# A change to a kernel

A Trainium2 kernel in raw Bass. Each change is traced through the code before it is run; then its result is given, and at the end why.

## The inputs

From the reference program:

~~~python
D_MODEL = 1024
BATCH = 1
SEQ = 512
DEPTH = 1
HEAD_DIM = 64
Q_BLOCK = 128
NSA_Q_HEADS = 8
NSA_KV_GROUPS = 2
NSA_HPG = NSA_Q_HEADS // NSA_KV_GROUPS
CMP_BLOCK = 32
CMP_STRIDE = 16
CMP_HIDDEN = 4 * HEAD_DIM
SLC_BLOCK = 64
N_SELECT = 16
N_LOCAL_FORCED = 2
WIN = 512
DIL_PATTERNS = ((128, 1), (512, 4), (2048, 16))
DIL_HPG = 4
DIL_HEADS = DIL_HPG * len(DIL_PATTERNS)
REL_BUCKETS = 32
REL_MAX_DIST = 2048
N_HEADS_TOTAL = NSA_Q_HEADS + DIL_HEADS
D_FF = 2816
EPS = 1e-6
NEG = -1e30
BIG = 1e30
NSA_Q_W = NSA_Q_HEADS * HEAD_DIM
NSA_KV_W = NSA_KV_GROUPS * HEAD_DIM
DIL_W = DIL_HEADS * HEAD_DIM
PROJ_WIDTHS = (NSA_Q_W, NSA_KV_W, NSA_KV_W, NSA_KV_W, NSA_KV_W, NSA_KV_W, NSA_KV_W,
               3 * NSA_Q_HEADS, DIL_W, DIL_W, DIL_W, D_MODEL, D_MODEL)
PROJ_WIDTH = sum(PROJ_WIDTHS)
BRANCH_A_W = NSA_Q_W
BRANCH_B_W = DIL_HPG * HEAD_DIM
kernel_name = "hybrid_nsa_dilated_macaron_block"
_drawn_inputs = setup_inputs
def setup_inputs(seed: int = 0) -> dict:
    key = jax.random.key(seed)
    ks = jax.random.split(key, 24)
    def w(k, shape, fan_in):
        return jax.random.normal(k, shape, jnp.float32) * fan_in ** -0.5
    def gain(k):
        return 1.0 + 0.05 * jax.random.normal(k, (DEPTH, D_MODEL), jnp.float32)
    L = DEPTH
    return {
        "x": jax.random.normal(ks[0], (BATCH, SEQ, D_MODEL), jnp.float32),
        "ffn1_norm_pre": gain(ks[1]),
        "ffn1_w_gu": w(ks[2], (L, D_MODEL, 2 * D_FF), D_MODEL),
        "ffn1_w_down": w(ks[3], (L, D_FF, D_MODEL), D_FF),
        "ffn1_norm_post": gain(ks[4]),
        "mix_norm_pre": gain(ks[5]),
        "w_in": w(ks[6], (L, D_MODEL, PROJ_WIDTH), D_MODEL),
        "cmp_pos_k": 0.1 * jax.random.normal(ks[7], (L, CMP_BLOCK, HEAD_DIM), jnp.float32),
        "cmp_w1_k": w(ks[8], (L, CMP_BLOCK * HEAD_DIM, CMP_HIDDEN), CMP_BLOCK * HEAD_DIM),
        "cmp_w2_k": w(ks[9], (L, CMP_HIDDEN, HEAD_DIM), CMP_HIDDEN),
        "cmp_pos_v": 0.1 * jax.random.normal(ks[10], (L, CMP_BLOCK, HEAD_DIM), jnp.float32),
        "cmp_w1_v": w(ks[11], (L, CMP_BLOCK * HEAD_DIM, CMP_HIDDEN), CMP_BLOCK * HEAD_DIM),
        "cmp_w2_v": w(ks[12], (L, CMP_HIDDEN, HEAD_DIM), CMP_HIDDEN),
        "w_branch_nsa": w(ks[13], (L, BRANCH_A_W, D_MODEL), BRANCH_A_W),
        "w_branch_dil": w(ks[14], (L, BRANCH_B_W, D_MODEL), BRANCH_B_W),
        "w_out": w(ks[15], (L, D_MODEL, D_MODEL), D_MODEL),
        "mix_norm_post": gain(ks[16]),
        "ffn2_norm_pre": gain(ks[17]),
        "ffn2_w_gu": w(ks[18], (L, D_MODEL, 2 * D_FF), D_MODEL),
        "ffn2_w_down": w(ks[19], (L, D_FF, D_MODEL), D_FF),
        "ffn2_norm_post": gain(ks[20]),
        "rel_bias": 0.1 * jax.random.normal(ks[21], (REL_BUCKETS, N_HEADS_TOTAL), jnp.float32),
    }
def setup_inputs(seed=0):
    import zlib
    import numpy as np
    out = dict(_drawn_inputs(seed))
    spreads = {}
    factors = {'cmp_pos_k': 5.941, 'ffn2_norm_post': 3.745}
    for name, (base, spread) in spreads.items():
        noise = np.random.default_rng([zlib.crc32(name.encode()), seed]).standard_normal(out[name].shape)
        drawn = base * np.exp(spread * noise) if base else spread * noise
        out[name] = __import__('jax').numpy.asarray(drawn.astype(out[name].dtype))
    for name, factor in factors.items():
        out[name] = (out[name] * factor).astype(out[name].dtype)
    return out
~~~

## The kernel

This version passes the check below. Parts that the changes do not touch are left out, as marked.

~~~python
import math
import concourse.bass as bass
import numpy as np
from concourse import mybir
F32 = mybir.dt.float32
F32R = mybir.dt.float32r
ALU = mybir.AluOpType
ACT = mybir.ActivationFunctionType
AX_X = mybir.AxisListType.X
P = 128
S, D, F = 512, 1024, 2816
NT = S // P
KD = D // P
KF = F // P
HD = 64
NSA_H, NSA_G, HPG = 8, 2, 4
DIL_H, SLOTS = 12, 4
CB, CS = 32, 16
NCMP = (S - CB) // CS + 1
CPAD = 32
BUCKETS, MAX_DIST = 32, 2048
EPS = 1e-6
SCALE = HD ** -0.5
MASKED = 1e30
BIGGEST = 3e38
QN = 0
KCMP, VCMP, KSLC, VSLC, KWIN, VWIN = (NSA_H * HD + i * NSA_G * HD for i in range(6))
GN = NSA_H * HD + 6 * NSA_G * HD
QD = GN + 3 * NSA_H
KDL = QD + DIL_H * HD
VDL = KDL + DIL_H * HD
GA = VDL + DIL_H * HD
GB = GA + D
DIL_KEYS = 2 * P
NSA_W = 640
CMP_W = 1024
D0_W = 384
D12_W = 256
NSA_AT, CMP_AT = 0, NSA_W
# ... lines 40 to 42 left out
TAB_W = D2_AT + D12_W
assert TAB_W == 5 * S
BIAS_PARTS = ((0, 1), (2, 3, 4))
BIAS_BANKS = (4, 5, 6, 4, 5)
CMP_ZERO = CB - 1 + CS * (CPAD - 1)
W = 2048
UP, DOWN = KF, KF // 2
FFN1 = 0
PROJ = FFN1 + UP + DOWN
NPROJ, NV, NCOMP = 10, 4, 4
MIX = PROJ + NPROJ
GATE = MIX + NV + NCOMP
NGATE = 8
BDIL = GATE + NGATE
BNSA = BDIL + 1
OUT = BNSA + 2
FFN2 = OUT + 4
STEPS = FFN2 + UP + DOWN
PAIR_PROJ = UP
PAIR_GATE = PAIR_PROJ + NV
PAIR_FFN2 = PAIR_GATE + NGATE
def bucket(d):
    d = np.maximum(d, 0)
    exact = BUCKETS // 2
    large = exact + (np.log(np.maximum(d, exact).astype(np.float32) / np.float32(exact))
                     / np.float32(math.log(MAX_DIST / exact)) * (BUCKETS - exact)).astype(np.int32)
    return np.where(d < exact, d, np.minimum(large, BUCKETS - 1))
# ... lines 70 to 103 left out
def place(row):
    kind, _, t, _ = row
    return (t // 2 * 2 if t % 2 else 4 + t // 2) + (kind == "w") * (1 if t % 2 else 2)
def layer_kernel(nc, x, g1_pre, w1_gu, w1_down, g1_post, gm_pre, w_in, pos_k, cw1_k, cw2_k,
                 pos_v, cw1_v, cw2_v, w_bn, w_bd, w_out, gm_post, g2_pre, w2_gu, w2_down, g2_post,
                 rel, onehot, out):
    DIL, CMP, NSA = units()
    NDU, NNU = len(DIL), len(NSA)
    N0 = NDU + NT
    K = 1024
    ARENA = 207 * K
    base = (nc.sbuf_base + 31) // 32 * 32
    nc.alloc_sbuf_tensor("arena", [P, ARENA], mybir.dt.uint8)
    def at(name, offset, shape, dt=F32):
        return nc.alloc_sbuf_tensor_at(name, [P] + shape, dt, offset=base + offset)
# ... lines 119 to 124 left out
    R = 96 * K
    Y = R + 88 * K
    SM = Y + 16 * K
# ... lines 128 to 146 left out
    v_all = at("v_all", R + 40 * K, [NT, D])
# ... lines 148 to 161 left out
    vb_lo = at("vb_lo", R + 76 * K, [16, 64], F32R)
    blk = at("blk", R + 80 * K, [16, 64])
    kb_hi = at("kb_hi", R + 84 * K, [16, 64], F32R)
    kb_lo = at("kb_lo", R + 88 * K, [16, 64], F32R)
    pair_k = at("pair_k", R + 92 * K, [NSA_G, S])
    pair_v = at("pair_v", R + 96 * K, [NSA_G, S])
    hid_row = at("hid_row", R + 80 * K, [2, 2, P])
    gates_row = at("gates_row", R + 96 * K, [S])
    vc_diag = at("vc_diag", R + 100 * K + 128, [NSA_G, HPG * HD])
    gates = at("gates", R + 102 * K + 128, [NT, NSA_H, 3])
    f_nsa = at("f_nsa", R + 102 * K + 512, [2, 8])
    f_c = at("f_c", R + 102 * K + 640, [NT, 8])
    nm_c = at("nm_c", R + 102 * K + 768, [2, 8])
# ... lines 175 to 189 left out
    o = [SM]
    def small(name, shape, dt=F32):
        t = at(name, o[0], shape, dt)
        o[0] += (4 * int(np.prod(shape)) + 31) // 32 * 32
        assert o[0] <= ARENA
        return t
    sq = small("sq", [S])
    acc = small("acc", [S])
    rb = at("rb", SM, [S])
# ... lines 199 to 201 left out
    ones = small("ones", [P])
# ... lines 203 to 205 left out
    rstd = small("rstd", [NT])
# ... lines 207 to 209 left out
    stat_d = small("stat_d", [16])
    c_p = small("c_p", [4, 2, SLOTS])
    c_n = small("c_n", [NT, 2, SLOTS])
    valid = small("valid", [1])
    warm = small("warm", [1])
    x_ss = small("x_ss", [NT])
    rstd_s = small("rstd_s", [4])
    kc_pad = small("kc_pad", [2 * NSA_G, CPAD])
    ps = nc.alloc_psum_tensor("ps", [P, 8, S], F32)
    vec_dram = nc.dram_tensor("bias_by_distance", [20, TAB_W], F32, kind="Internal").ap()
    rep_n = nc.dram_tensor("bias_rows_sparse", [P, NSA_H, NSA_W], F32, kind="Internal").ap()
    rep_d0 = nc.dram_tensor("bias_rows_dense", [P, SLOTS, D0_W], F32, kind="Internal").ap()
    rep_d1 = nc.dram_tensor("bias_rows_strided4", [P, SLOTS, D12_W], F32, kind="Internal").ap()
    rep_d2 = nc.dram_tensor("bias_rows_strided16", [P, SLOTS, D12_W], F32, kind="Internal").ap()
    rep_c = nc.dram_tensor("bias_rows_compressed", [CPAD, NSA_H, CMP_W], F32, kind="Internal").ap()
    st_dram = nc.dram_tensor("dilated_stats", [S, 16], F32, kind="Internal").ap()
    c_dram = nc.dram_tensor("dilated_weights", [S, 8], F32, kind="Internal").ap()
    sem = lambda name: nc.alloc_semaphore(name)
    raw_loaded = [sem("raw_loaded0"), sem("raw_loaded1")]
    hi_half, g1_loaded = sem("hi_half"), sem("g1_loaded")
    xfT_done, xf_copied, y_copied, o_ready = sem("xfT_done"), sem("xf_copied"), sem("y_copied"), sem("o_ready")
    g_scaled, up_scaled, x_summed = sem("g_scaled"), sem("up_scaled"), sem("x_summed")
# ... lines 232 to 236 left out
    xT_done = sem("xT_done")
    act_read, dve_read = sem("act_read"), sem("dve_read")
    h_ready, hhi_ready, hlo_ready = sem("h_ready"), sem("hhi_ready"), sem("hlo_ready")
    y_done, y_squared, y_summed = sem("y_done"), sem("y_squared"), sem("y_summed")
    ss_done, sd_ready, rstd_ready, rb_ready = sem("ss_done"), sem("sd_ready"), sem("rstd_ready"), sem("rb_ready")
    x_scaled, x_new, x_new_pool, x_squared = sem("x_scaled"), sem("x_new"), sem("x_new_pool"), sem("x_squared")
    xhi_ready, xlo_ready, gates_scaled, gn_scaled, rstd_s_done = (
        sem("xhi_ready"), sem("xlo_ready"), sem("gates_scaled"), sem("gn_scaled"), sem("rstd_s_done"))
    rstd_s_ready = sem("rstd_s_ready")
    oT_done, out_stored = sem("oT_done"), sem("out_stored")
    biases_loaded, bias_n_loaded, cmp_loaded = sem("biases_loaded"), sem("bias_n_loaded"), sem("cmp_loaded")
    wg_loaded, wg_hi_ready, wg_lo_ready = sem("wg_loaded"), sem("wg_hi_ready"), sem("wg_lo_ready")
    gn_done, gates_ready = sem("gn_done"), sem("gates_ready")
    pairs_loaded, blk_ready, bhi_ready, blo_ready = [sem("pair_k_loaded"), sem("pair_v_loaded")], sem("blk_ready"), sem("bhi_ready"), sem("blo_ready")
    hid_ready, c2_done, kc_ready = sem("hid_ready"), sem("c2_done"), sem("kc_ready")
    hidT_done, hidT_ready, g_row_ready, gT_done = sem("hidT_done"), sem("hidT_ready"), sem("g_row_ready"), sem("gT_done")
    s_done, s_biased, p_ready, pT_done, pT_ready, o_read = (
        sem("s_done"), sem("s_biased"), sem("p_ready"), sem("pT_done"), sem("pT_ready"), sem("o_read"))
    yc_ready = sem("yc_ready")
    stats_stored, stats_loaded, e_in, e_ready, c_ready, c_stored, c_loaded = (
        sem("stats_stored"), sem("stats_loaded"), sem("e_in"), sem("e_ready"), sem("c_ready"), sem("c_stored"), sem("c_loaded"))
    w2_loaded = sem("w2_loaded")
    cT_gains = sem("gains_transposed")
    gains_ready = sem("gains_ready")
    o_nsa_read = sem("o_nsa_read")
    pv_done = sem("pv_done")
    odil_scaled, ydT_done, yd_summed, ydhi_ready, ydlo_ready = (
        sem("odil_scaled"), sem("ydT_done"), sem("yd_summed"), sem("ydhi_ready"), sem("ydlo_ready"))
    y_nsa_ready, ynT_done, ynhi_ready, ynlo_ready = sem("y_nsa_ready"), sem("ynT_done"), sem("ynhi_ready"), sem("ynlo_ready")
# ... lines 266 to 271 left out
    MODES = ((0, 0), (0, 1), (1, 0))
# ... lines 273 to 275 left out
    def stat_dil(row):
        _, j, t, _ = row
        g, slot = j // SLOTS, j % SLOTS
        if g == 0:
            return st_0[:, t, 0, slot:slot + 1], st_0[:, t, 1, slot:slot + 1]
        return (st_p[:, t, 2 * (g - 1), slot:slot + 1], st_p[:, t, 2 * (g - 1) + 1, slot:slot + 1])
    def stat_nsa(turn):
        def of(row):
            i = 8 * (turn % 2) + place(row)
            return stat_m[:, i:i + 1], stat_d[:, i:i + 1]
        return of
    def stats_of(u):
        return stat_dil if u < NDU else stat_nsa((u - N0) // 5)
    def paired_views(dst, c):
        out = []
        for h in range(2):
            to = dst[:, c % 2, :].rearrange("p (k h g d) -> p k h g d", h=2, g=2, d=HD)[:, :, h]
            of = ring_raw[:, c % 2, :].rearrange("p (k g h d) -> p k g h d", h=2, g=2, d=HD)[:, :, :, h]
            out.append((to, of))
        return out
    def y_event(p, m):
        if p == 1:
            return (w_used, OUT + m // 2 + 1) if m % 2 else (y_done, KD - 1 + m // 2 + 1)
        first, end = (0, PROJ) if p == 0 else (KD - 1 + 4, STEPS)
        return (y_done, first + m + 1) if m < KD - 1 else (w_used, end)
    FIN = (((0, 4, 0), (1, 5, 0), (2, 6, 0)), ((3, 4, 1), (4, 5, 2)), ((5, 4, 4), (6, 5, 5), (7, 6, 5)))
    def xlo_event(r, m):
        return xlo_ready, KD * r + m + 1
    def x_event(r, m):
        if r in (1, 2):
            return x_new_pool, KD * (r - 1) + m + 1
        return x_new, m + 1
    def square_of(p, m):
        return acc if m == 0 else sq if m % 2 else sq_mix if p == 1 else sq_ffn
    def b_event(m):
        return (b_done, m + 1) if m < KD - 1 else (w_used, BDIL + 1)
    def a_event(m):
        return (a_done, m + 1 - m // 4) if m % 4 < 3 else (w_used, BNSA + m // 4 + 1)
    ALL = DIL + CMP + NSA
    NU = len(ALL)
    block = nc.Block()
    with block:
        @block.sync
        def _(sp):
            for t in range(NT):
                sp.dma_start(x_tok[:, t, :], x[t * P:t * P + P, :]).then_inc(x_loaded[t], 16)
            def load(i, c, first, second):
                if not (isinstance(i, int) and 2 * i + c < 2):
                    sp.wait_ge(lo_ready, 2 * i + (c - 1))
                for dst, src in (first, second):
                    sp.dma_start(dst, src).then_inc(raw_loaded[c % 2], 16)
            def view(c, inner):
                return ring_raw[:, c % 2, :].rearrange("p (k c) -> p k c", c=inner)
            def load_up(w_gu, base, i, u):
                v = view(base + u, 256)
                load(i, base + u,
                     (v[:, :, 0:P], by_k(w_gu[:, bass.ds(i * (2 * P) + u * P, P)])),
                     (v[:, :, P:256], by_k(w_gu[:, bass.ds(i * (2 * P) + (u * P + F), P)])))
            def load_down(w_down, base, i, u):
                v = view(base + u, D)
                load(i, base + u, (v[:, 0, :], w_down[bass.ds(i * (4 * P) + 2 * u * P, P), :]),
                     (v[:, 1, :], w_down[bass.ds(i * (4 * P) + (2 * u + 1) * P, P), :]))
            def load_cols(n, w, c0):
                v = view(n, 256)
                src = by_k(w[:, c0:c0 + 256])
                load(0, n, (v[:, 0:4, :], src[:, 0:4, :]), (v[:, 4:8, :], src[:, 4:8, :]))
            def load_two(n, w, c0, c1):
                v = view(n, 256)
                load(0, n, (v[:, :, 0:P], by_k(w[:, c0:c0 + P])), (v[:, :, P:256], by_k(w[:, c1:c1 + P])))
            def load_ffn(w_gu, w_down, base):
                for u in range(2):
                    load_up(w_gu, base, 0, u)
                with sp.Fori(1, UP // 2) as i:
                    for u in range(2):
                        load_up(w_gu, base, i, u)
                load_down(w_down, base + UP, 0, 0)
                with sp.Fori(0, (DOWN - 1) // 2) as i:
                    for u in range(1, 3):
                        load_down(w_down, base + UP, i, u)
# ... lines 355 to 358 left out
            load_two(PROJ + 3, w_in, KSLC, KWIN)
            for i in range(3):
                load_cols(PROJ + 4 + i, w_in, QD + 256 * i)
            for i in range(3):
                load_cols(PROJ + 7 + i, w_in, KDL + 256 * i)
            for i, w1 in enumerate((cw1_k, cw1_k, cw1_v, cw1_v)):
                if i == 0:
                    load_two(MIX, w_in, VSLC, VWIN)
                else:
                    load_cols(MIX + 2 * i, w_in, VDL + 256 * (i - 1))
                load_cols(MIX + 2 * i + 1, w1[(i % 2) * D:(i % 2) * D + D, :], 0)
            for i in range(NGATE):
                load_cols(GATE + i, w_in, GA + 256 * i)
            v = view(BDIL, D)
            load(0, BDIL, (v[:, 0, :], w_bd[0:P, :]), (v[:, 1, :], w_bd[P:2 * P, :]))
            for i in range(2):
# ... lines 375 to 385 left out
        def _(pool):
            pool.memset(ident[:, :], 0.0).then_inc(consts, 1)
            pool.memset(ones[:, :], 1.0).then_inc(consts, 1)
            pool.memset(eps[:, :], EPS).then_inc(consts, 1)
            pool.memset(valid[:, :], 1.0).then_inc(consts, 1)
# ... lines 391 to 397 left out
            def add_y(r):
                for m in range(KD):
                    pool.wait_ge(x_scaled, KD * (r - 1) + m + 1)
                    pool.tensor_tensor(xres[:, m, :], xres[:, m, :], ysb[:, m, :], ALU.add).then_inc(x_new_pool, 1)
            def sum_squares(r):
                for m in range(1, KD):
                    pool.wait_ge(x_squared, KD * (r - 1) + m + 1)
                    if m > 1:
                        pool.wait_ge(x_summed, (KD - 1) * (r - 1) + m - 1)
                    pool.tensor_tensor(acc[:, :], x_sq[:, 0, :] if m == 1 else acc[:, :], x_sq[:, m, :],
                                       ALU.add).then_inc(x_summed, 1)
# ... lines 409 to 418 left out
            def spread(rows, step, first, width):
                n, heads, w = rows.shape
                return bass.AP(tensor=rows.tensor, offset=first, ap=[[heads * w - step, n], [w, heads], [1, width]])
            add_y(1)
            sum_squares(1)
            pool.wait_ge(w_used, PROJ)
            pool.dma_start(wg_raw[:, :, :], by_k(w_in[:, GN:GN + 24])).then_inc(wg_loaded, 16)
            for dst, w2 in ((w2k[:, :, 0, :], cw2_k), (w2k[:, :, 1, :], cw2_k), (w2v[:, :, :], cw2_v)):
                pool.dma_start(dst, w2.rearrange("(c p) d -> p c d", p=P)).then_inc(w2_loaded, 16)
# ... lines 428 to 430 left out
            for g in range(NSA_G):
                for h in range(HPG):
                    src = bass.AP(tensor=rep_c.tensor, offset=(g * HPG + h) * CMP_W + CMP_ZERO - (CB - 1),
                                  ap=[[NSA_H * CMP_W - CS, CPAD], [1, S]])
                    pool.dma_start(bias_cT[h * CPAD:(h + 1) * CPAD, g, :], src).then_inc(cmp_loaded, 16)
            pool.wait_ge(dve_read, 3)
            for i, pair in enumerate((pair_k, pair_v)):
                for g in range(NSA_G):
                    src = kv4[g * HD:g * HD + HD, i, :]
                    pool.dma_start(pair[0:HD, g, :], src).then_inc(pairs_loaded[i], 16)
                    pool.dma_start(pair[HD:P, g, 0:S - 1], src[:, 1:S]).then_inc(pairs_loaded[i], 16)
            pool.wait_ge(s_done, NDU)
            pool.dma_start(bias_n[:, :, :], spread(rep_n, 1, P - 1, S)).then_inc(bias_n_loaded, 16)
            pool.wait_ge(p_ready, NDU)
            pool.dma_start(st_dram.rearrange("(l r) c -> l (r c)", r=4),
                           st_p[:, :, :, :].rearrange("p a b c -> p (a b c)")).then_inc(stats_stored, 16)
            pool.wait_ge(stats_stored, 16)
            pool.dma_start(st_n[:, :, :, :].rearrange("p t a b -> p t (a b)"),
# ... lines 449 to 457 left out
            for g in range(3):
                for r in range(4):
                    c = e_n[:, 0, r, :] if g == 0 else c_p[:, r, g - 1, :]
                    pool.tensor_tensor(o_dil[:, g, r, :, :], o_dil[:, g, r, :, :],
                                       c.unsqueeze(2).broadcast_to([P, SLOTS, HD]), ALU.mult).then_inc(odil_scaled, 1)
            add_y(2)
            sum_squares(2)
        @block.scalar
        def _(act):
            def hi(i, c, paired=False):
                act.wait_ge(raw_loaded[c % 2], 32 * i + 32 * (c // 2 + 1))
                if not (isinstance(i, int) and 2 * i + c < 2):
                    act.wait_ge(w_used, 2 * i + (c - 1))
                for dst, src in paired_views(ring_hi, c) if paired else [(ring_hi[:, c % 2, :], ring_raw[:, c % 2, :])]:
                    e = act.activation(dst, src, ACT.Copy)
                e.then_inc(hi_ready, 1)
            def hi_halves(n):
                act.wait_ge(raw_loaded[n % 2], 32 * (n // 2 + 1))
                act.wait_ge(w_used, n - 1)
                for half, done in ((slice(0, W // 2), hi_half), (slice(W // 2, W), hi_ready)):
                    act.activation(ring_hi[:, n % 2, half], ring_raw[:, n % 2, half], ACT.Copy).then_inc(done, 1)
            def root(i):
                act.wait_ge(ss_done, i)
                act.activation(sd[:, :], ps[:, 7 if i == 5 else 4 if i % 2 else 6, 0:S:P], ACT.Sqrt, scale=1.0 / D,
                               bias=eps[:, :]).then_inc(sd_ready, 1)
            def warm_root():
                act.wait_ge(consts, 6)
                act.activation(warm[:, :], eps[:, :], ACT.Sqrt, scale=1.0 / D, bias=eps[:, :])
            def round_x(r, g, chunks=range(KD)):
                for m in chunks:
                    act.wait_ge(*x_event(r, m))
                    act.activation(xn_hi[:, m, :], xres[:, m, :], ACT.Copy, scale=gains[:, g, m:m + 1]).then_inc(xhi_ready, 1)
                    if r:
                        act.activation(x_sq[:, m, :], xres[:, m, :], ACT.Square).then_inc(x_squared, 1)
            def take_y(p, m):
                if m == 0:
                    warm_root()
                act.wait_ge(*y_event(p, m))
                if m >= 3:
                    act.wait_ge(y_summed, (KD - 2) * p + m - 2)
                act.activation(square_of(p, m)[:, :], ps[:, m, :], ACT.Square).then_inc(y_squared, 1)
                if p == 2:
                    act.activation(y_gained[:, m, :], ps[:, m, :], ACT.Copy, scale=gains[:, 5, m:m + 1]).then_inc(y_copied, 1)
                else:
                    act.activation(ysb[:, m, :], ps[:, m, :], ACT.Copy)
            def copy_x(part):
                for j, bank, copies in FIN[part]:
                    act.wait_ge(xfT_done, j + 1)
                    act.activation(x_fin[j // NT][:, j % NT, :], ps[:, bank, :], ACT.Copy).then_inc(xf_copied, 1)
            def ffn(base, pair0, h0, p):
                def up(i, u):
                    act.wait_ge(g_scaled, 2 * i + (h0 + u + 1))
                    act.activation(silu_g[:, u, :], silu_g[:, u, :], ACT.Silu).then_inc(act_read, 1)
                    if p == 2 and isinstance(i, int) and u == 1:
                        copy_x(2)
                    if not (isinstance(i, int) and 2 * i + u == 0):
                        hi(i, base + u + 2)
                    act.wait_ge(h_ready, 2 * i + (h0 + u + 1))
                    act.activation(hT_hi[:, bass.ds(i * (2 * S) + u * S, S)], h_f32[:, u, :], ACT.Copy).then_inc(hhi_ready, 1)
                if p:
                    copy_x(0)
# ... lines 519 to 522 left out
                for u in range(2):
                    up(0, u)
                    for c in BIAS_PARTS[u] if p == 0 else ():
                        act.wait_ge(vec_mm, c + 1)
                        act.activation(bias_vec[0:20, c * S:c * S + S], ps[0:20, BIAS_BANKS[c], :], ACT.Copy,
                                       scale=-1.0).then_inc(vec_copied, 1)
                with act.Fori(1, UP // 2) as i:
                    for u in range(2):
# ... lines 531 to 555 left out
            act.wait_ge(x_sums, NT)
            act.activation(sd[:, :], x_ss[:, :], ACT.Sqrt, scale=1.0 / D, bias=eps[:, :]).then_inc(sd_ready, 1)
            hi(0, 1)
            ffn(FFN1, 0, 0, 0)
# ... lines 560 to 563 left out
            for i in range(NPROJ):
# ... lines 565 to 567 left out
                if i == 1:
                    act.wait_ge(wg_loaded, 16)
                    act.activation(wg_hi[:, :, :], wg_raw[:, :, :], ACT.Copy).then_inc(wg_hi_ready, 1)
                if i in (6, 8):
                    act.wait_ge(blk_ready, 2 if i == 6 else 4)
                    act.activation((kb_hi if i == 6 else vb_hi)[:, :, :], blk[:, :, :], ACT.Copy).then_inc(bhi_ready, 1)
            for i in range(NV):
                n = MIX + 2 * i
                act.wait_ge(w_used, n + 1)
                hi_halves(n + 2)
                if i == 2:
                    act.wait_ge(rstd_s_ready, 1)
                for t in range(2):
                    e = act.activation(v_all[:, t, 256 * i:256 * i + 256], ps[:, 2 * ((MIX + i) % 2), t * 256:t * 256 + 256],
                                       ACT.Copy, scale=(rstd if i < 2 else rstd_s)[:, t:t + 1])
                e.then_inc(act_read, 1)
                act.wait_ge(w_used, n + 2)
                hi_halves(n + 3)
                if i % 2:
                    act.activation(hid_row[0:64, i // 2, :, :].rearrange("p c j -> p (c j)"), ps[0:64, 4 + i // 2, 0:256],
                                   ACT.Silu).then_inc(hid_ready, 1)
            def exps(u):
# ... lines 590 to 594 left out
                if NDU <= u < N0:
                    act.activation(p_sb[:, u % 2, 0:256], s_sb[:, u % 2, 0:256], ACT.Exp, scale=-1.0).then_inc(p_ready, 1)
                    return
                c0 = 0
# ... lines 599 to 605 left out
            def take_o(u):
                act.wait_ge(pv_done, u + 1)
                _, j, r0, _ = ALL[u][0]
                rows = len(ALL[u])
                act.activation(o_dil[:, j // SLOTS, r0:r0 + rows, j % SLOTS, :],
                               heads2(ps[:, 5 + u % 2, 0:HD * rows]), ACT.Copy).then_inc(o_read, 1)
            for u in range(NU):
                exps(u)
                if u == 5:
                    act.wait_ge(gn_scaled, 1)
                    act.activation(gates_row[0:24, :], gates_row[0:24, :], ACT.Sigmoid).then_inc(g_row_ready, 1)
                if 3 <= u < NDU + 3:
                    take_o(u - 3)
                if u == N0 + 8:
                    act.wait_ge(e_in, 1)
                    act.activation(e_n[:, :, :, :], e_n[:, :, :, :], ACT.Exp, scale=-1.0).then_inc(e_ready, 1)
            act.wait_ge(y_nsa_ready, 1)
            for i in range(NGATE):
                n = GATE + i
                act.wait_ge(gates_scaled, i + 1)
                both = sig[:, 2 * i:2 * i + 2, :].rearrange("p a b -> p (a b)")
                act.activation(both, both, ACT.Sigmoid).then_inc(act_read, 1)
                hi(0, n + 2)
                if i == 4:
                    for c in range(2):
                        act.wait_ge(yd_summed, 3 * (c + 1))
                        act.activation(yd_hi[:, c, :], yd[:, c, :], ACT.Copy).then_inc(ydhi_ready, 1)
                if i == 6:
                    for c in range(4):
                        act.wait_ge(ynT_done, c + 1)
                        act.activation(yn_hi[:, c, :], ps[:, 4 + c, :], ACT.Copy).then_inc(ynhi_ready, 1)
            hi(0, BDIL + 2)
            for i in range(2):
                for m in range(4 * i, 4 * i + 4):
                    act.wait_ge(merged, m + 1)
                    act.activation(xn_hi[:, m, :], mrg[:, m % 2, 1, :], ACT.Copy).then_inc(mhi_ready, 1)
                hi(0, BNSA + i + 2)
            for i in range(4):
# ... lines 644 to 652 left out
        def _(dve):
            chained = [0]
            def chain(instruction):
                chained[0] += 1
                instruction.then_inc(dve_chain, 1)
                dve.wait_ge(dve_chain, chained[0])
            def lo(i, c, paired=False):
                dve.wait_ge(hi_ready, 2 * i + (c + 1))
                whole = [(ring_lo[:, c % 2, :], ring_raw[:, c % 2, :])]
                rounded = [ring_hi[:, c % 2, :]]
                if paired:
                    whole, rounded = paired_views(ring_lo, c), [dst for dst, _ in paired_views(ring_hi, c)]
                for (dst, src), r in zip(whole, rounded):
                    e = dve.tensor_tensor(dst, src, f32(r), ALU.subtract)
                e.then_inc(lo_ready, 1)
            def lo_halves(n, count):
                for half, ready, at in ((slice(0, W // 2), hi_half, count), (slice(W // 2, W), hi_ready, n + 1)):
                    dve.wait_ge(ready, at)
                    e = dve.tensor_tensor(ring_lo[:, n % 2, half], ring_raw[:, n % 2, half], f32(ring_hi[:, n % 2, half]), ALU.subtract)
                e.then_inc(lo_ready, 1)
            def invert(i):
                dve.wait_ge(sd_ready, i + 1)
                dve.reciprocal(rstd[:, :], sd[:, :]).then_inc(rstd_ready, 1)
                dve.wait_ge(rb_ready, i + 1)
            def lo_x(r, g, m):
                dve.wait_ge(xhi_ready, KD * r + m + 1)
                dve.scalar_tensor_tensor(out=xn_lo[:, m, :], in0=xres[:, m, :], scalar=gains[:, g, m:m + 1],
                                         in1=f32(xn_hi[:, m, :]), op0=ALU.mult, op1=ALU.subtract).then_inc(xlo_ready, 1)
            def sum_y(p, m):
                dve.wait_ge(y_squared, KD * p + m + 1)
                if m >= 2:
                    dve.wait_ge(y_summed, (KD - 2) * p + m - 1)
                dve.tensor_tensor(acc[:, :], acc[:, :], square_of(p, m)[:, :], ALU.add).then_inc(y_summed, 1)
            def add_y(p, g, then):
                invert(2 * p + 1)
                for m in range(KD + 1):
                    if m < KD:
                        dve.scalar_tensor_tensor(out=ysb[:, m, :], in0=ysb[:, m, :], scalar=gains[:, g, m:m + 1],
                                                 in1=ps[:, 5, :], op0=ALU.mult, op1=ALU.mult).then_inc(x_scaled, 1)
                    if m >= 2:
                        then(m - 2)
                then(KD - 1)
# ... lines 695 to 752 left out
            dve.wait_ge(sd_ready, 1)
            dve.reciprocal(rstd[:, :], sd[:, :]).then_inc(rstd_ready, 1)
            dve.wait_ge(cT_gains, 2)
            chain(dve.tensor_copy(gains[:, 1:6, :].rearrange("p a b -> p (a b)"), ps[:, 6, KD:6 * KD]))
# ... lines 757 to 767 left out
            chain(dve.tensor_copy(rb[:, :], ps[:, 7, :]))
            def take(dst, n, scale, strided):
                for c in range(2):
                    to, of, by = dst[:, c, :], ps[:, 2 * (n % 2) + c, :], rb[:, :]
                    if strided:
                        to = to.rearrange("p (r l) -> p l r", r=4)
                        of, by = of.rearrange("p (l r) -> p l r", r=4), by.rearrange("p (l r) -> p l r", r=4)
                    e = dve.scalar_tensor_tensor(out=to, in0=of, scalar=scale, in1=by, op0=ALU.mult, op1=ALU.mult)
                e.then_inc(dve_read, 1)
            def blocks(i, pair):
                dve.wait_ge(pairs_loaded[i], 64)
# ... lines 779 to 810 left out
                    b_hi, b_lo = (kb_hi, kb_lo) if i == 6 else (vb_hi, vb_lo)
                    dve.wait_ge(bhi_ready, (i - 4) // 2)
                    dve.tensor_tensor(b_lo[:, :, :], blk[:, :, :], f32(b_hi[:, :, :]), ALU.subtract).then_inc(blo_ready, 1)
            for i in range(NV):
                n = MIX + 2 * i
                dve.wait_ge(w_used, n + 1)
                if i == 0:
                    dve.wait_ge(rstd_s_done, 1)
                    dve.tensor_copy(rstd_s[:, :], ps[:, 6, 0:4]).then_inc(rstd_s_ready, 1)
                if i == 2:
                    dve.wait_ge(rstd_s_ready, 1)
                for t in (2, 3):
                    e = dve.tensor_scalar(v_all[:, t, 256 * i:256 * i + 256], ps[:, 2 * ((MIX + i) % 2) + 1, (t - 2) * 256:(t - 1) * 256],
                                          (rstd if i < 2 else rstd_s)[:, t:t + 1], None, ALU.mult)
                e.then_inc(dve_read, 1)
                lo_halves(n + 2, 2 * i + 1)
                lo_halves(n + 3, 2 * i + 2)
            dve.wait_ge(hidT_done, 1)
            dve.tensor_copy(hid_k[:, :, :].rearrange("p c n -> p (c n)"), ps[:, 6, 0:P])
            for g in range(NSA_G):
# ... lines 831 to 837 left out
                dve.tensor_copy(kc_pad[rows, g, :], ps[rows, 5, g * CPAD:g * CPAD + CPAD])
            for h in range(HPG):
                rows = slice(h * CPAD, (h + 1) * CPAD)
                e = dve.tensor_copy(vc_diag[rows, :, h * HD:h * HD + HD], heads2(ps[rows, 5, P:2 * P]))
            e.then_inc(kc_ready, 1)
            dve.wait_ge(gn_done, 1)
            dve.tensor_tensor(gates_row[0:24, :], ps[0:24, 7, :], rb[0:24, :], ALU.mult).then_inc(gn_scaled, 1)
            def bias_of(row):
                kind, h, t, keys = row
                if kind == "d0":
                    return bias_d0[:, h, DIL_KEYS - P * len(keys):DIL_KEYS]
                if kind == "d12":
                    return bias_d12[:, h - SLOTS, :]
                return bias_n[:, h, S - P * len(keys):S]
# ... lines 852 to 872 left out
            def take_pT(u):
                dve.wait_ge(pT_done, u + 1)
                if u >= 2:
                    dve.wait_ge(pv_done, u - 1)
                w = P * sum(len(row[3]) for row in ALL[u])
                dve.tensor_copy(pT_sb[:, u % 2, 0:w], ps[:, 3 + u % 2, 0:w]).then_inc(pT_ready, 1)
# ... lines 879 to 881 left out
            def cmp_sums(t):
                u = NDU + t
                dve.wait_ge(p_ready, u + 1)
                chain(dve.tensor_reduce(den_c[:, :], by_head(p_sb[:, u % 2, 0:256]), AX_X, ALU.add))
            def cmp_factors(t):
                chain(dve.reciprocal(den_c[:, :], den_c[:, :]))
                chain(dve.tensor_tensor(f_c[:, t, :], den_c[:, :], gates[:, t, :, 0], ALU.mult))
                if t == 0:
                    chain(dve.tensor_scalar(f_c[:, t, :], f_c[:, t, :], valid[:, :], None, ALU.mult))
            def cmp_out(t):
                dve.wait_ge(pv_done, NDU + t + 1)
                dve.tensor_tensor(y_nsa[:, t, :, :], heads2(ps[:, 7 - t % 2, :]), spread_head(f_c[:, t, :], HD),
                                  ALU.mult).then_inc(yc_ready, 1)
            def take_head(turn):
                h = turn // 2 + HPG * (turn % 2)
# ... lines 897 to 916 left out
            def dil_weights():
                dve.wait_ge(stats_loaded, 16)
                st = lambda g, k: st_0[:, :, k, :] if g == 0 else st_n[:, :, 2 * (g - 1) + k, :]
                chain(dve.tensor_tensor(w_n[:, :, :], st(0, 0), st(1, 0), ALU.min))
                chain(dve.tensor_tensor(w_n[:, :, :], w_n[:, :, :], st(2, 0), ALU.min))
                for g in range(3):
                    e = dve.tensor_tensor(e_n[:, g, :, :], st(g, 0), w_n[:, :, :], ALU.subtract)
                e.then_inc(e_in, 1)
            def dil_norm():
                st = lambda g, k: st_0[:, :, k, :] if g == 0 else st_n[:, :, 2 * (g - 1) + k, :]
                dve.wait_ge(e_ready, 1)
                chain(dve.tensor_tensor(w_n[:, :, :], e_n[:, 0, :, :], st(0, 1), ALU.mult))
                for g in (1, 2):
                    chain(dve.tensor_tensor(st(g, 1), e_n[:, g, :, :], st(g, 1), ALU.mult))
                    chain(dve.tensor_tensor(w_n[:, :, :], w_n[:, :, :], st(g, 1), ALU.add))
                chain(dve.reciprocal(w_n[:, :, :], w_n[:, :, :]))
                for g in (1, 2):
                    dve.tensor_tensor(c_n[:, :, g - 1, :], e_n[:, g, :, :], w_n[:, :, :], ALU.mult)
                dve.tensor_tensor(e_n[:, 0, :, :], e_n[:, 0, :, :], w_n[:, :, :], ALU.mult).then_inc(c_ready, 1)
# ... lines 936 to 1030 left out
        def _(pe):
            def part(kind, slot, k0, width):
                return ring[kind][:, slot, k0:k0 + width]
            def cols_step(slot, norm=None, between={}):
                for k in range(KD):
                    if k in between:
                        between[k]()
                    if norm is not None:
                        pe.wait_ge(*xlo_event(norm, k))
                    for c in range(2):
                        for i, (a, b) in enumerate(MODES):
                            e = pe.matmul(ps[:, 2 * slot + c, :], part(a, slot, k * 256 + c * P, P), xn[b][:, k, :],
                                          start=(k == 0 and i == 0), stop=(k == KD - 1 and i == 2))
                e.then_inc(w_used, 1)
            def keep_warm(n, bank):
                for _ in range(n):
                    pe.matmul(ps[:, bank, 0:P], ident[:, :], ident[:, :], start=True, stop=True)
            def column_sums(bank, src, first, last):
                for t in range(NT):
                    e = pe.matmul(ps[:, bank, t * P:t * P + P], src[:, t * P:t * P + P], ones[:, :],
                                  start=(first and t == 0), stop=last, skip_group_check=True)
                return e
            def spread_rstd(i, bank, warm):
                keep_warm(warm, 6 if i == 0 else 3)
                pe.wait_ge(rstd_ready, i + 1)
                for t in range(NT):
                    e = pe.matmul(ps[:, bank, t * P:t * P + P], rstd[:, t:t + 1].broadcast_to([P, P]), ident[:, :],
                                  start=True, stop=True)
                e.then_inc(rb_ready, 1)
            def transpose_gains():
                pe.wait_ge(gains_loaded, 112)
                pe.transpose(ps[:, 6, 0:80], gains_row[0:80, :], ident[0:80, 0:80]).then_inc(cT_gains, 1)
            def x_by_token(part):
                for j, bank, copies in FIN[part]:
                    if copies:
                        pe.wait_ge(xf_copied, copies)
                    for c in range(4):
                        e = pe.transpose(ps[:, bank, c * P:c * P + P],
                                         xres[:, j // NT * 4 + c, j % NT * P:j % NT * P + P], ident[:, :])
                    e.then_inc(xfT_done, 1)
            def sum_x(r):
                pe.wait_ge(x_summed, (KD - 1) * r)
                if r == 2:
                    pe.wait_ge(xf_copied, 3)
                column_sums(6, acc[:, :], True, True).then_inc(ss_done, 1)
            def sum_squares(p, bank):
                pe.wait_ge(y_summed, (KD - 2) * (p + 1))
                column_sums(bank, acc[:, :], True, False)
                pe.wait_ge(y_squared, KD * (p + 1))
                column_sums(bank, square_of(p, KD - 1)[:, :], False, True).then_inc(ss_done, 1)
            def norm_y(p):
                sum_squares(p, 4)
                spread_rstd(2 * p + 1, 5, 3)
                keep_warm(8, 3)
            def ffn(base, pair0, h0, p, norm):
                def up(i, u):
                    pe.wait_ge(lo_ready, 2 * i + (base + u + 1))
                    if not (isinstance(i, int) and 2 * i + u < 2):
                        pe.wait_ge(up_scaled, 2 * i + (h0 + u - 1))
                    first = isinstance(i, int) and i == 0
                    cols_step((base + u) % 2, norm if first and u == 0 else None,
                              {3: lambda: x_by_token(1), 4: lambda: sum_x(2), 6: lambda: spread_rstd(4, 7, 0)} if first and u == 1 and p else
                              {4: transpose_gains, 7: lambda: spread_rstd(0, 7, 0)} if first and u == 0 and not p else {})
# ... lines 1094 to 1108 left out
                for u in range(2):
# ... lines 1110 to 1112 left out
                    if p == 0:
                        pe.wait_ge(small_loaded, 32)
                        pe.wait_ge(tab_ready, 1)
                        for c in BIAS_PARTS[u]:
                            if c >= 3:
                                pe.wait_ge(vec_copied, c - 2)
                            pe.matmul(ps[0:20, BIAS_BANKS[c], :], tab[0:BUCKETS + 1, :], onehot_sb[0:BUCKETS + 1, c * S:c * S + S],
                                      start=True, stop=True).then_inc(vec_mm, 1)
                with pe.Fori(1, UP // 2) as i:
                    for u in range(2):
# ... lines 1123 to 1151 left out
            def proj(i, u):
                pe.wait_ge(lo_ready, 2 * i + (PROJ + u + 1))
                first = isinstance(i, int) and i == 0
                if not first:
                    pe.wait_ge(dve_read, 2 * i + (u - 1))
                cols_step((PROJ + u) % 2, 1 if first and u == 0 else None,
                          {4: lambda: sum_x(1), 6: lambda: spread_rstd(2, 7, 0)} if first and u else {})
# ... lines 1159 to 1170 left out
                for l in range(8):
                    for q, (a, b) in enumerate(MODES):
                        e = pe.matmul(ps[0:64, 4 + kv, 0:256], blocks[b][:, 8 * (i % 2) + l, :], part(a, n % 2, l * 256, 256),
                                      start=(i % 2 == 0 and l == 0 and q == 0), stop=(i % 2 == 1 and l == 7 and q == 2),
                                      skip_group_check=True)
                e.then_inc(w_used, 1)
            for r in range(4):
                e = pe.matmul(ps[:, 6, r:r + 1], rb[0:1, r:S:4], ones[0:1, 0:1], start=True, stop=True)
            e.then_inc(rstd_s_done, 1)
            for i in range(NV):
                n = MIX + 2 * i
                pair = 2 * ((MIX + i) % 2)
                pe.wait_ge(lo_ready, n + 1)
                pe.wait_ge(act_read, PAIR_PROJ + i - 1)
                pe.wait_ge(dve_read, NPROJ + i - 1)
                for t in range(NT):
                    tokens = slice(t * P, t * P + P) if i < 2 else slice(t, S, 4)
                    for k in range(KD):
                        for q, (a, b) in enumerate(MODES):
                            e = pe.matmul(ps[:, pair + t // 2, (t % 2) * 256:(t % 2) * 256 + 256],
                                          xn[b][:, k, tokens], part(a, n % 2, k * 256, 256),
                                          start=(k == 0 and q == 0), stop=(k == KD - 1 and q == 2))
                e.then_inc(w_used, 1)
# ... lines 1194 to 1218 left out
            def widen(row):
                kind, h, t, _ = row
                if (kind, t) == ("w", 0) or h == DIL_H - 1:
                    return 0, 0
                return (HD, 0) if (kind, t) == ("w", 2) else (0, HD)
# ... lines 1224 to 1261 left out
            def transposes(u):
                pe.wait_ge(p_ready, u + 1)
                if u >= 2:
                    pe.wait_ge(pT_ready, u - 1)
                n = sum(len(row[3]) for row in ALL[u])
                for x in range(n):
                    e = pe.transpose(ps[:, 3 + u % 2, x * P:x * P + P], p_sb[:, u % 2, x * P:x * P + P], ident[:, :])
                e.then_inc(pT_done, 1)
            def values(u):
# ... lines 1271 to 1294 left out
                e.then_inc(pv_done, 1)
            pe.wait_ge(dve_read, NPROJ + NV)
            pe.wait_ge(act_read, PAIR_GATE)
            for i in range(NU + 3):
                if i == 8:
# ... lines 1300 to 1307 left out
                if i < NU:
                    scores(i)
                if 2 <= i < NU + 2:
                    transposes(i - 2)
                u = i - 3
                if u >= 0:
                    if 2 <= u < NDU:
                        pe.wait_ge(o_read, u - 1)
                    if u == N0 + 5:
                        pe.wait_ge(yc_ready, NT)
                    if u >= N0 + 10 and (u - N0) % 5 == 0:
                        pe.wait_ge(o_nsa_read, (u - N0) // 5 - 1)
                    values(u)
            pe.wait_ge(s_biased, NU)
            pe.wait_ge(pT_ready, NU)
            def gate_pair(i):
                for u in range(2):
                    pe.wait_ge(lo_ready, 2 * i + (GATE + u + 1))
                    pe.wait_ge(act_read, 2 * i + (PAIR_GATE + u - 1))
                    cols_step((GATE + u) % 2)
            with pe.Fori(0, 2) as i:
# ... lines 1329 to 1353 left out
            for m in range(KD):
# ... lines 1355 to 1360 left out
                e.then_inc(b_done if m < KD - 1 else w_used, 1)
            pe.wait_ge(act_read, PAIR_FFN2)
            for m in range(KD):
                n = BNSA + m // 4
# ... lines 1365 to 1390 left out
            def y_by_token(j):
                for c in range(4):
                    e = pe.transpose(ps[:, j, c * P:c * P + P], y_gained[:, j // NT * 4 + c, j % NT * P:j % NT * P + P], ident[:, :])
                e.then_inc(oT_done, 1)
# ... lines 1395 to 1403 left out
INPUTS = ["x", "ffn1_norm_pre", "ffn1_w_gu", "ffn1_w_down", "ffn1_norm_post", "mix_norm_pre", "w_in",
# ... lines 1405 to 1407 left out
def kernel(**inputs):
# ... lines 1409 to 1418 left out
    for name, a in arrays.items():
        args.append(nc.dram_tensor(name, a.shape, mybir.dt.from_np(a.dtype), kind="ExternalInput").ap())
    args.append(nc.dram_tensor("out", (S, D), F32, kind="ExternalOutput").ap())
# ... lines 1422 to 1425 left out
~~~

## The check

Each version is built for the chip and then run in the instruction-level simulator with its race detector on. The run must end, and the outputs must be finite and agree with the reference within bounds. A version can fail by a data race, a semaphore race, a deadlock, NaN or inf, wrong values, a read of memory that it has not written, or a refusal by the build. The simulator fills memory that was never written with NaN and refuses most reads of bytes that still belong to an earlier tile.

## Change 1, to the kernel above

~~~diff
--- before.py
+++ after.py
@@ -165,6 +165,7 @@
     kb_lo = at("kb_lo", R + 88 * K, [16, 64], F32R)
     pair_k = at("pair_k", R + 92 * K, [NSA_G, S])
     pair_v = at("pair_v", R + 96 * K, [NSA_G, S])
+    v_nat = at("v_nat", R + 92 * K, [NT, 2 * 256])
     hid_row = at("hid_row", R + 80 * K, [2, 2, P])
     gates_row = at("gates_row", R + 96 * K, [S])
     vc_diag = at("vc_diag", R + 100 * K + 128, [NSA_G, HPG * HD])
@@ -213,7 +214,6 @@
     valid = small("valid", [1])
     warm = small("warm", [1])
     x_ss = small("x_ss", [NT])
-    rstd_s = small("rstd_s", [4])
     kc_pad = small("kc_pad", [2 * NSA_G, CPAD])
     ps = nc.alloc_psum_tensor("ps", [P, 8, S], F32)
     vec_dram = nc.dram_tensor("bias_by_distance", [20, TAB_W], F32, kind="Internal").ap()
@@ -222,6 +222,7 @@
     rep_d1 = nc.dram_tensor("bias_rows_strided4", [P, SLOTS, D12_W], F32, kind="Internal").ap()
     rep_d2 = nc.dram_tensor("bias_rows_strided16", [P, SLOTS, D12_W], F32, kind="Internal").ap()
     rep_c = nc.dram_tensor("bias_rows_compressed", [CPAD, NSA_H, CMP_W], F32, kind="Internal").ap()
+    v_dram = nc.dram_tensor("strided_values", [S, 2 * 256], F32, kind="Internal").ap()
     st_dram = nc.dram_tensor("dilated_stats", [S, 16], F32, kind="Internal").ap()
     c_dram = nc.dram_tensor("dilated_weights", [S, 8], F32, kind="Internal").ap()
     sem = lambda name: nc.alloc_semaphore(name)
@@ -240,9 +241,8 @@
     y_done, y_squared, y_summed = sem("y_done"), sem("y_squared"), sem("y_summed")
     ss_done, sd_ready, rstd_ready, rb_ready = sem("ss_done"), sem("sd_ready"), sem("rstd_ready"), sem("rb_ready")
     x_scaled, x_new, x_new_pool, x_squared = sem("x_scaled"), sem("x_new"), sem("x_new_pool"), sem("x_squared")
-    xhi_ready, xlo_ready, gates_scaled, gn_scaled, rstd_s_done = (
-        sem("xhi_ready"), sem("xlo_ready"), sem("gates_scaled"), sem("gn_scaled"), sem("rstd_s_done"))
-    rstd_s_ready = sem("rstd_s_ready")
+    xhi_ready, xlo_ready, gates_scaled, gn_scaled = (
+        sem("xhi_ready"), sem("xlo_ready"), sem("gates_scaled"), sem("gn_scaled"))
     oT_done, out_stored = sem("oT_done"), sem("out_stored")
     biases_loaded, bias_n_loaded, cmp_loaded = sem("biases_loaded"), sem("bias_n_loaded"), sem("cmp_loaded")
     wg_loaded, wg_hi_ready, wg_lo_ready = sem("wg_loaded"), sem("wg_hi_ready"), sem("wg_lo_ready")
@@ -256,6 +256,7 @@
     stats_stored, stats_loaded, e_in, e_ready, c_ready, c_stored, c_loaded = (
         sem("stats_stored"), sem("stats_loaded"), sem("e_in"), sem("e_ready"), sem("c_ready"), sem("c_stored"), sem("c_loaded"))
     w2_loaded = sem("w2_loaded")
+    v_stored, v_loaded = sem("v_stored"), sem("v_loaded")
     cT_gains = sem("gains_transposed")
     gains_ready = sem("gains_ready")
     o_nsa_read = sem("o_nsa_read")
@@ -293,6 +294,8 @@
             of = ring_raw[:, c % 2, :].rearrange("p (k g h d) -> p k g h d", h=2, g=2, d=HD)[:, :, :, h]
             out.append((to, of))
         return out
+    def v_of(i, t):
+        return v_nat[:, t, 256 * i:256 * i + 256] if i < 2 else v_all[:, t, 256 * (i - 2):256 * (i - 1)]
     def y_event(p, m):
         if p == 1:
             return (w_used, OUT + m // 2 + 1) if m % 2 else (y_done, KD - 1 + m // 2 + 1)
@@ -362,10 +365,10 @@
             for i in range(3):
                 load_cols(PROJ + 7 + i, w_in, KDL + 256 * i)
             for i, w1 in enumerate((cw1_k, cw1_k, cw1_v, cw1_v)):
-                if i == 0:
-                    load_two(MIX, w_in, VSLC, VWIN)
+                if i == 2:
+                    load_two(MIX + 2 * i, w_in, VSLC, VWIN)
                 else:
-                    load_cols(MIX + 2 * i, w_in, VDL + 256 * (i - 1))
+                    load_cols(MIX + 2 * i, w_in, VDL + (256 * (i + 1) if i < 2 else 0))
                 load_cols(MIX + 2 * i + 1, w1[(i % 2) * D:(i % 2) * D + D, :], 0)
             for i in range(NGATE):
                 load_cols(GATE + i, w_in, GA + 256 * i)
@@ -439,6 +442,11 @@
                     src = kv4[g * HD:g * HD + HD, i, :]
                     pool.dma_start(pair[0:HD, g, :], src).then_inc(pairs_loaded[i], 16)
                     pool.dma_start(pair[HD:P, g, 0:S - 1], src[:, 1:S]).then_inc(pairs_loaded[i], 16)
+            pool.wait_ge(act_read, PAIR_PROJ + 2)
+            pool.wait_ge(dve_read, NPROJ + 2)
+            pool.dma_start(v_dram.rearrange("(t p) c -> p t c", p=P), v_nat[:, :, :]).then_inc(v_stored, 16)
+            pool.wait_ge(v_stored, 16)
+            pool.dma_start(v_all[:, :, 512:1024], v_dram.rearrange("(l r) c -> l r c", r=4)).then_inc(v_loaded, 16)
             pool.wait_ge(s_done, NDU)
             pool.dma_start(bias_n[:, :, :], spread(rep_n, 1, P - 1, S)).then_inc(bias_n_loaded, 16)
             pool.wait_ge(p_ready, NDU)
@@ -575,11 +583,9 @@
                 n = MIX + 2 * i
                 act.wait_ge(w_used, n + 1)
                 hi_halves(n + 2)
-                if i == 2:
-                    act.wait_ge(rstd_s_ready, 1)
                 for t in range(2):
-                    e = act.activation(v_all[:, t, 256 * i:256 * i + 256], ps[:, 2 * ((MIX + i) % 2), t * 256:t * 256 + 256],
-                                       ACT.Copy, scale=(rstd if i < 2 else rstd_s)[:, t:t + 1])
+                    e = act.activation(v_of(i, t), ps[:, 2 * ((MIX + i) % 2), t * 256:t * 256 + 256],
+                                       ACT.Copy, scale=rstd[:, t:t + 1])
                 e.then_inc(act_read, 1)
                 act.wait_ge(w_used, n + 2)
                 hi_halves(n + 3)
@@ -814,14 +820,9 @@
             for i in range(NV):
                 n = MIX + 2 * i
                 dve.wait_ge(w_used, n + 1)
-                if i == 0:
-                    dve.wait_ge(rstd_s_done, 1)
-                    dve.tensor_copy(rstd_s[:, :], ps[:, 6, 0:4]).then_inc(rstd_s_ready, 1)
-                if i == 2:
-                    dve.wait_ge(rstd_s_ready, 1)
                 for t in (2, 3):
-                    e = dve.tensor_scalar(v_all[:, t, 256 * i:256 * i + 256], ps[:, 2 * ((MIX + i) % 2) + 1, (t - 2) * 256:(t - 1) * 256],
-                                          (rstd if i < 2 else rstd_s)[:, t:t + 1], None, ALU.mult)
+                    e = dve.tensor_scalar(v_of(i, t), ps[:, 2 * ((MIX + i) % 2) + 1, (t - 2) * 256:(t - 1) * 256],
+                                          rstd[:, t:t + 1], None, ALU.mult)
                 e.then_inc(dve_read, 1)
                 lo_halves(n + 2, 2 * i + 1)
                 lo_halves(n + 3, 2 * i + 2)
@@ -841,6 +842,7 @@
                 e = dve.tensor_copy(vc_diag[rows, :, h * HD:h * HD + HD], heads2(ps[rows, 5, P:2 * P]))
             e.then_inc(kc_ready, 1)
             dve.wait_ge(gn_done, 1)
+            dve.wait_ge(v_stored, 16)
             dve.tensor_tensor(gates_row[0:24, :], ps[0:24, 7, :], rb[0:24, :], ALU.mult).then_inc(gn_scaled, 1)
             def bias_of(row):
                 kind, h, t, keys = row
@@ -1174,9 +1176,6 @@
                                       start=(i % 2 == 0 and l == 0 and q == 0), stop=(i % 2 == 1 and l == 7 and q == 2),
                                       skip_group_check=True)
                 e.then_inc(w_used, 1)
-            for r in range(4):
-                e = pe.matmul(ps[:, 6, r:r + 1], rb[0:1, r:S:4], ones[0:1, 0:1], start=True, stop=True)
-            e.then_inc(rstd_s_done, 1)
             for i in range(NV):
                 n = MIX + 2 * i
                 pair = 2 * ((MIX + i) % 2)
@@ -1184,7 +1183,7 @@
                 pe.wait_ge(act_read, PAIR_PROJ + i - 1)
                 pe.wait_ge(dve_read, NPROJ + i - 1)
                 for t in range(NT):
-                    tokens = slice(t * P, t * P + P) if i < 2 else slice(t, S, 4)
+                    tokens = slice(t * P, t * P + P)
                     for k in range(KD):
                         for q, (a, b) in enumerate(MODES):
                             e = pe.matmul(ps[:, pair + t // 2, (t % 2) * 256:(t % 2) * 256 + 256],
@@ -1311,6 +1310,8 @@
                     transposes(i - 2)
                 u = i - 3
                 if u >= 0:
+                    if u == 2 * SLOTS:
+                        pe.wait_ge(v_loaded, 16)
                     if 2 <= u < NDU:
                         pe.wait_ge(o_read, u - 1)
                     if u == N0 + 5:
~~~

### Trace

1. The hunks in order.
 - `v_nat` is a new SBUF name at `R + 92 * K`, shape `[NT, 512]`.
 - `rstd_s` is removed from the small area, so `kc_pad` moves.
 - `v_dram`, an Internal DRAM tensor `[512, 512]`, is added.
 - `rstd_s_done` and `rstd_s_ready` go; `v_stored` and `v_loaded` come.
 - `v_of(i, t)` selects `v_nat` for i = 0, 1 and `v_all` for i = 2, 3.
 - Sync loads the value weights in a new order.
 - Pool gets two waits, a store, a wait and a load into `v_all[:, :, 512:1024]`.
 - Scalar and vector write `v_of` with `rstd`; the `rstd_s` copy and waits go.
 - Vector waits for `v_stored` before writing `gates_row`.
 - PE loses four small matmuls on bank 6 and uses contiguous tokens.
 - PE waits for `v_loaded` at `u == 2 * SLOTS`.

2. Do weights and destinations agree? Sync at i = 0 takes `VDL + 256 * 1`, and at i = 1 `VDL + 256 * 2`. At i = 2 it loads VSLC and VWIN, at i = 3 `VDL + 0`. In the earlier order `v_all` columns 0:256 held VSLC/VWIN, 256:512 VDL+0, 512:768 VDL+256 and 768:1024 VDL+512. Now `v_of(2)` is columns 0:256 and `v_of(3)` is `256*(3-2):256*(3-1)` = 256:512. `v_nat` columns 0:256 hold VDL+256 and 256:512 hold VDL+512, and the load sends 0:512 to 512:1024. All four groups match. The odd steps still load `cw1_k` twice, then `cw1_v` twice, at `MIX + 2 * i + 1`.

3. Does the token permutation match? The matmul for t has output partition p = token 128t + p. The store views `v_dram` as `"(t p) c -> p t c"`, so row 128t + p receives `v_nat[p, t, :]`. The load views it as `"(l r) c -> l r c"` with r = 4, so `v_all[l, r, 512:]` receives row 4l + r. The removed `slice(t, S, 4)` gave partition l the token t + 4l. For example token 130 is stored from p = 2, t = 1 and read back at l = 32, r = 2, where the old slice put it. Both views have the shape [128, 4, 512], fp32 on both sides, with no cast, and the SBUF partition is dim 0.

4. Is the scale right? `rstd[:, t:t+1]` holds tokens 128t + p, because `column_sums` writes each block of 128 tokens and `root` reads `0:S:P`. The old `rstd_s` existed only for the strided tokens. `rstd` stays as it is until the next `invert`, in the vector program's later output normalization. Scaling rows before permuting them gives the same values.

5. What bytes does `v_nat` cover? 4 * 512 * 4 = 8192 bytes, R+92K to R+100K. `pair_k` is R+92K..96K, `pair_v` R+96K..100K, `gates_row` R+96K..98K. `kb_lo` ends at R+92K, and `vc_diag` starts at R+100K+128. Planes t = 0, 1 lie on `pair_k`, planes 2, 3 on `pair_v`. The end is below SM = R+104K, so `acc` and `rb` are untouched. Placements in the left-out allocation lines cannot be checked.

6. Can scalar overwrite `pair_k` while it is still read? Its first `v_nat` write comes after `act.wait_ge(blk_ready, 4)` at i = 8, and after `w_used` reaches MIX + 1. The body of `blocks` is partly left out. The count 4 is the one scalar uses before it reads the second block, so the packing that consumes both pairs is behind it. Vector writes planes 2 and 3 after its own block work for i = 8, and again after the `w_used` wait. The pair DMAs had landed before that, by `pairs_loaded[i]` at 64, four DMAs of 16. Nothing printed leaves a pair read open.

7. Is the store ordered after all `v_nat` writes? `act_read` stands at PAIR_PROJ = 22 when the loop begins and gains one per trip: 24 after i = 1. `dve_read` goes from NPROJ = 10 to 12 after i = 1. Pool waits for `PAIR_PROJ + 2` = 24 and `NPROJ + 2` = 12. Each increment is on the last of two instructions; the Trainium skill's PSUM page says the scalar and vector queues are strict FIFO and an engine-attached update fires on completion. Each plane of `v_nat` is written before the value Pool waits for.

8. Is the DRAM round trip ordered? Both DMAs leave Pool. The Trainium skill's DMA page says one queue does not order them, and that the full increment means landed. `pool.wait_ge(v_stored, 16)` stands between them, and `v_stored` has a single incrementer. Hence the read-back sees the stored rows.

9. Does the load collide in `v_all`? It writes columns 512:1024 of each plane while trips i = 2 and i = 3 write 0:256 and 256:512. These are disjoint bytes. Does the earlier start of the load meet an older tenant? Trips i = 0 and 1 used to write columns 0:512 of all four planes before this point, so `v_all` was already free at plane granularity; a tenant only in the upper half of a plane would have to be in left-out allocations.

10. Who reads these columns? `values(u)` for the strided heads. PE waits for `v_loaded` >= 16 at u = 8. Dense heads have rows with 1, 2, 2, 2 key blocks, seven blocks, and a bank of 512 columns holds four, so two units per slot give 2 * 4 = 8 dense units, indices 0 to 7. That agrees with `2 * SLOTS`. The body of `units` is left out, so the dense-first order is not proven by a printed line. Later units follow on the same PE queue. Columns 0:512 are covered by `pe.wait_ge(dve_read, NPROJ + NV)` = 14 and `act_read` >= PAIR_GATE = 26.

11. Can `gates_row` overwrite unsaved values? It lies on plane 2 of `v_nat`. The vector write now follows `dve.wait_ge(v_stored, 16)`, so the store's read is over. The scalar sigmoid follows `gn_scaled`. Vector's score work stands after this wait in its stream too. `hid_k` is written before it, and its address is in a left-out line; its overlap is undetermined.

12. Is there a cycle? Vector waits for `v_stored`; Pool needs `act_read` 24 and `dve_read` 12, both made earlier in the vector and scalar streams. PE at u = 8 waits for `v_loaded`, which needs only the store. Pool's wait for `s_done` >= NDU stands after the load, so it does not block it. No loop closes.

13. What leaves with the removed lines? PE no longer writes bank 6 columns 0:4, and vector no longer reads them; the next printed use, `ps[:, 6, 0:P]`, has its own `hidT_done`. Scalar's `rstd_s_ready` wait guarded only `rstd_s`. Its `rstd` reads at i = 2, 3 follow those at i = 0, 1, which already needed the statistic. `kc_pad` moves down 32 bytes and stays aligned; the small area shrinks.

14. Weighing: counts, permutation, scale and the waits hold. The riskiest access is scalar and vector writing `v_nat` over the pairs and `gates_row` coming back over it; `blk_ready` 4 closes the first, `dve.wait_ge(v_stored, 16)` the second. The remaining doubt is a left-out tile in R+92K..100K, or the unit order. The forecast is a pass.

Verdict before the run: it passes the check (chance of passing: 83 in 100).

### Result

The version failed with a data race.

~~~text
RaceCondition: Single-core race (core 0)
READ(v_all_75) without proper synchronization with prior op WRITE(v_all_75) that updates v_loaded to 16, but this READ only waited on v_loaded >= 0. The prior op is SDMA packets on SWDGE queue 0 (qPoolDynamic) engines 0,1,2,3,4,5,6,7,8,9,10,11,12,13,14,15 (#32 on engine 0).
Prior Instruction I-524 :  PL DMACopy wait:S[v_stored]>=16 out=[dt.float32@v_all_75_set+512:[[4096, 128], [1024, 4], [1, 512]]] in=[dt.float32@strided_values_set:[[512, 512], [1, 1], [1, 512]]] queue=qPoolDynamic mode=Copy oob_is_err=True cce_op=AluOpType.bypass single_packet=False ant_dge_precooked=False  update:S[v_loaded]+=16
Current Instruction I-4248 :  PE Matmult wait:S[pT_ready]>=7 out=[dt.float32@ps_set+2560:[[4096, 128], [1, 128]]] in=[dt.float32@v_all_75_set+448:[[4096, 128], [1, 128]], dt.float32@pT_sb_82_set:[[1024, 128], [1, 128]]] start_tensor_calc=True stop_tensor_calc=True tile_size=(128, 128) tile_position=(0, 0) 
~~~

## Trying a fix

The PE `Matmult` reads 128 columns of `v_all` from offset 448, so columns 448:576, and had waited on `v_loaded` for nothing. Pool's DMA writes 512 columns from offset 512. The last dense head, slot 3, sits at 256 + 3 * 64 = 448 and needs only 448:512. `widen` returns `(0, HD)` for it, which adds the neighbour's 64 columns, 512:576. Its `pT_ready` wait of 7 and output offset 2560, bank 5, fit unit 6, likely the first of that head's units 6 and 7. The change's wait stands at `u == 2 * SLOTS`, unit 8. It was placed by the columns heads use, not those matmuls read. The wait must precede unit 6. Slots 0 to 2 end at 512 even widened, and PE queue order covers later units. Moving the wait leaves the matmul shape and data path alone.

~~~diff
--- before.py
+++ after.py
@@ -1311,5 +1311,5 @@
                 u = i - 3
                 if u >= 0:
-                    if u == 2 * SLOTS:
+                    if u == 2 * SLOTS - 2:
                         pe.wait_ge(v_loaded, 16)
                     if 2 <= u < NDU:
~~~

With the wait at unit 6, every matmul reaching column 512 or beyond follows the full count of 16; widened slots 0 to 2 stop at 512. No cycle arises: the load needs `v_stored`, `act_read` 24 and `dve_read` 12, all reached before the attention units, and Pool's `s_done` wait stands behind it. What remains is a second fault hidden later in the run, such as a left-out tenant of the reused bytes. A pass is likely. Chance of passing: 87 in 100.

The patched version passed the check.

The pass confirms that the read of 512:576 now follows the load; the patched version was not run on a chip. For the check the patch cures the fault: it adds a real order and gives up only the overlap of the load with PE's work between the new and the old place of the wait. The forecast's "all reached before the attention units" is false for `v_stored`: PE has no printed wait for it there, though vector waits for it before `gates_row`. Unit numbers rest on the left-out `units`, and the use of `widen` in the matmul rests on left-out lines, though the message prints the range 448:576.

## Why change 1 failed

The deciding rule comes from the check's message: every byte that an instruction reads counts, wanted or not.

In the passing kernel, scalar and vector wrote the columns on both sides of column 512. PE's waits `dve_read` >= `NPROJ + NV` and `act_read` >= `PAIR_GATE` before the unit loop covered the widened read as well.

The extra columns pair slot 3's probabilities with another head's values, so they must be discarded or overwritten in the passing kernel too.

On a chip. Only the checker objects to this; by the code and the pages no harm to the result on a chip follows (not run).

The trace in hindsight. Step 10 went wrong. It asked who reads the loaded columns and answered "`values(u)` for the strided heads", assuming that each head reads only its own 64 columns. The printed `widen(row)` was never visited. Its exemption for `h == DIL_H - 1` shows that the pad runs into the next head's columns. Step 10's count of eight dense units agrees with the result; the footprint was wrong.

Step 9 treated the 512 border as clean from the writers' side, which is true, but step 14 weighed only the writers over `v_nat` and no reader near that border. Its statement that the waits hold is false: the wait for `v_loaded` stood after the first read across the border. Steps 3, 7, 8 and 11 hold: the token map, `act_read` 24 and `dve_read` 12, the wait between the two DMAs, and the `v_stored` guard over `gates_row`. The patched version keeps all of these and passes. The accesses that step 14 called riskiest were not where the fault lay.

To carry over. When part of a buffer gets a new writer with its own semaphore, compute the full column range of each reader near the border, padding such as `widen` included, and place the wait before the first reader that crosses it.
